# Two token-mixing layers with squared-ReLU MLPs and normalisation over 512 tokens

A Trainium2 kernel in raw Bass, and a series of changes to it. Each change is traced through the code, then its result is given.

The kernel streams 94 weight chunks through two slots: the sync engine loads `w_raw`, the scalar engine copies it to `w_hi`, and GPSIMD subtracts to get `w_lo`, ordered by `raw_loaded`, `hi_done` and `lo_done`. The tensor engine forms each GEMM tile from three partial products in PSUM and counts it in `gemm_done`; the readers count it back in `gemm_evac0` and `gemm_evac1` by tile parity. Most tiles alternate between banks 0 and 1, while the six in `SIDE_BY_SIDE` have banks 4 and 5 through `gb`. In the second mixing layer the list `ORDER1` interleaves weight slices, chunk recurrences, convolution taps and post-processing, and the scalar, tensor and vector engines have their own handlers for the steps that concern them. Named semaphores carry every dependency between engines.

## The inputs

The reference program's inputs, by name, type and shape:

~~~text
x: float32 [1, 512, 1024]
norm_mix: float32 [2, 1024]
norm_ffn: float32 [2, 1024]
w_up: float32 [2, 1024, 4096]
w_down: float32 [2, 4096, 1024]
norm_final: float32 [1024]
even_w_in: float32 [1, 1024, 2576]
even_w_out: float32 [1, 1024, 1024]
gla_w_alpha2: float32 [1, 16, 256]
gla_b_alpha: float32 [1, 256]
gla_norm: float32 [1, 512]
sgu_ln_g: float32 [1, 512]
sgu_ln_b: float32 [1, 512]
sgu_w: float32 [1, 4, 128, 128]
sgu_b: float32 [1, 4, 128]
odd_w_in: float32 [1, 1024, 2720]
odd_w_out: float32 [1, 1024, 1024]
rwkv_mu: float32 [1, 1696]
rwkv_w0: float32 [1, 512]
rwkv_w2: float32 [1, 32, 512]
rwkv_a0: float32 [1, 512]
rwkv_a2: float32 [1, 32, 512]
rwkv_g2: float32 [1, 96, 512]
rwkv_k_k: float32 [1, 512]
rwkv_k_a: float32 [1, 512]
rwkv_r_k: float32 [1, 8, 64]
rwkv_gn_g: float32 [1, 512]
rwkv_gn_b: float32 [1, 512]
conv_w: float32 [1, 31, 512]
conv_b: float32 [1, 512]
conv_ln_g: float32 [1, 512]
conv_ln_b: float32 [1, 512]
~~~

## The kernel

This version passes the check below. Parts that the changes do not touch are left out, as marked.

~~~python
import concourse.bass as bass
from concourse import mybir
from contextlib import ExitStack
import numpy as np
D = 1024
SEQ = 512
FF = 4 * D
P = 128
KD = D // P
TT = SEQ // P
GLA_CHUNK = 64
RW_CHUNK = 128
TAPS = 31
CT = 4
HALF_K = FF // 2 // P
EXP_HALF = float(np.exp(-0.5))
LEVELS = 7
MIX0 = [1, 4, 4, 2, 2, 4, 4, 4, 4, 4, 4]
MIX1 = [2] * 11
OUTP = [2] * 4
MLPC = ([2] * 8 + [1] * 8) * 2
TILES = MIX0 + OUTP + MLPC + MIX1 + OUTP + MLPC
CHUNKS = len(TILES)
ROWS = [0, 2, 4, 3, 14, 15, 5, 7, 6, 1, 16, 17, 8, 10, 9, 18, 19, 11, 13, 12, 20, 21]
FIRST_TILE = [sum(TILES[:n]) for n in range(CHUNKS + 1)]
# ... lines 26 to 30 left out
COLS = {}
# ... lines 32 to 36 left out
NCOL = sum(n for _, n in COLS.values())
MSRC, MCOLS = {}, {}
# ... lines 39 to 42 left out
NSRC = sum(n for _, n in MSRC.values())
NMASK = sum(n for _, n in MCOLS.values())
def build(nc, xT_in, weights, cols_in, mats_in, masks_in, sgu_ln_in, sgu_w_in, alpha_w_in, low_w_in, out):
    f32, f32r, u8 = mybir.dt.float32, mybir.dt.float32r, mybir.dt.uint8
    ALU, ACT, AX = mybir.AluOpType, mybir.ActivationFunctionType, mybir.AxisListType
    MUL, ADD, SUB = ALU.mult, ALU.add, ALU.subtract
    ctx = ExitStack()
    with ctx:
        def tensors(stack):
            def sb(name, shape, dt=f32):
                return stack.enter_context(nc.sbuf_tensor(name, shape, dt))
            return sb
# ... lines 55 to 67 left out
        IDENT, ONES, BLK = mats[:, 0, :], mats[:, 1, :], mats[:, 2, :]
        EPS_RMS, EPS_LN, EPS_GN, ONE = (eps[:, i:i + 1] for i in range(4))
        def col(name, i=0):
            at = COLS[name][0] + i
            return cols[:, at:at + 1]
        def mask(name, a=0, b=512):
            at = MCOLS[name][0]
            return masks[:, at + a:at + b]
# ... lines 76 to 91 left out
        with ExitStack() as own:
# ... lines 93 to 113 left out
            S = sb("S", [P, 8, 2, P])
# ... lines 115 to 123 left out
        with ExitStack() as own:
            sb = tensors(own)
            AR = sb("AR", [P, 2, TT, 2, P])
# ... lines 127 to 132 left out
            SC = sb("SC", [P, 8, 512])
            X = sb("X", [P, 8, P])
            XT = sb("XT", [P, 8, P])
            TX = sb("TX", [P, 8, P])
# ... lines 137 to 154 left out
            G = sb("G", [P, P])
            U = sb("U", [P, P])
# ... lines 157 to 161 left out
        ps = ctx.enter_context(nc.psum_tensor("ps", [P, 8, 512], f32))
        def bank(b, a=0, c=512):
            return ps[:, b, a:c]
        def as2(ap, B):
            return ap.rearrange("p (q b) -> p q b", b=B)
        sems = {}
        def s(name):
            if name not in sems:
                sems[name] = ctx.enter_context(nc.semaphore(name))
            return sems[name]
        block = ctx.enter_context(nc.Block())
        def half_of(t, b, B, side):
            v = t[:, :, :].rearrange("p y (q h b) -> p (y q) h b", h=2, b=B)
            q = P // (2 * B)
            return v[:, 4 * b * q:4 * (b + 1) * q, side, :]
        def half_of_one(t, yy, B, side):
            return t[:, yy, :].rearrange("p (q h b) -> p q h b", h=2, b=B)[:, :, side, :]
        SIDE_BY_SIDE = [FIRST_TILE[n] + t for n in (N_MLP0, N_MIX1, N_MLP1) for t in range(2)]
        def gb(g):
            return 4 + g % 2 if g in SIDE_BY_SIDE else g % 2
        def freed(g):
            return s(f"gemm_evac{g % 2}"), g // 2 - (1 if g - 2 in SIDE_BY_SIDE else 0)
        def evacuated(g, i=0):
            return s(f"gemm_evac{g % 2}"), g // 2 + 1 + i
        NORMS = ["norm_mix0", "norm_ffn0", "norm_mix1", "norm_ffn1", "norm_final"]
# ... lines 187 to 205 left out
        TOK = {"v": (v_tok, 1), "sv": (sv, 5), "u": (u_tok, 7), "g": (g_tok, 9)}
        def quarters(tiles):
            return [("slice", t, q) for t in tiles for q in range(4)]
        def taps_in(c, counts):
            ends = [sum(counts[:i + 1]) for i in range(len(counts))]
            return [[("taps", c, e - n, e)] if n else [] for n, e in zip(counts, ends)]
        ORDER1 = [("slice", t, q) for q in range(4) for t in (0, 2)] + quarters([4])[:2] + [("zw", 0)] \
            + quarters([4])[2:3] + [("za", 0), ("decay_v", 0, 0), ("ksq", 0)] \
            + [("decay", 0, 1), ("decay_v", 0, 1)] + quarters([4])[3:] + [("ks", 0), ("ks_v", 0), ("decay", 0, 2)] \
            + [("decay_v", 0, 2)] + quarters([3]) + [("dyn", 0, 0)] + quarters([14]) \
            + [("dyn", 0, 1)] + quarters([15])[:3] + [("bonus", 0), ("slice", 15, 3)]
        FILL = {0: [5, 7, 6, 1, 16, 17], 1: [8, 10, 9, 18, 19], 2: [11, 13, 12], 3: [20, 21]}
        SCORE_N = {0: [1] * 6, 1: [1] * 6, 2: [1, 1, 1, 1, 0, 1], 3: [2, 2, 1, 1, 1, 1]}
        LEVEL_N = {0: [1] * 6, 1: [1] * 6, 2: [1, 1, 1, 1, 0, 0], 3: [0] * 6}
        STATE_N = {0: [2, 1] * 4, 1: [1] * 8, 2: [1, 0, 1, 0, 1, 0, 0, 0], 3: [0] * 8}
        LEVEL_TAPS = {0: [5, 5, 2, 4, 1, 2, 3], 1: [5, 5, 2, 2, 1, 1, 3], 2: [5, 5, 2, 2, 1, 1, 3],
                      3: [1, 3, 5, 2, 5, 4, 5]}
        for c in range(CT):
            gaps = quarters(FILL[c])
            def fill(n):
                took = gaps[:n]
                del gaps[:n]
                return took
            left = TAPS - sum(LEVEL_TAPS[c])
            taps = taps_in(c, LEVEL_TAPS[c] + ([left, 0, 0, 0] if c == 3 else
                                               [0, left // 2, left - left // 2, 0]))
            mid, end, late = [[] for _ in range(LEVELS)], [[] for _ in range(LEVELS)], []
            if c:
                for i, lv in enumerate((1, 2, 3, 6)):
                    mid[lv] += [("post", c - 1, i)]
                    end[lv] += [("post_v", c - 1, i)]
            if c + 1 < CT:
                mid[1] += [("zw", c + 1)]
                mid[2] += [("za", c + 1)]
                end[2] += [("decay_v", c + 1, 0)]
                mid[3] += [("decay", c + 1, 1), ("ksq", c + 1)]
                end[3] += [("decay_v", c + 1, 1)]
                mid[4] += [("ks", c + 1), ("decay", c + 1, 2)]
                end[4] += [("ks_v", c + 1), ("decay_v", c + 1, 2)]
                end[5] += [("dyn", c + 1, 0)]
                late += [("dyn", c + 1, 1)]
            for i in range(6):
                ORDER1 += [("scores", c, i)] + fill(SCORE_N[c][i])
            ORDER1 += taps[0]
            for lv in range(1, LEVELS):
                ORDER1 += [("tx", c, lv, 0), ("tx", c, lv, 1)] + mid[lv] + fill(LEVEL_N[c][lv - 1])
                ORDER1 += [("dx", c, lv, 0), ("dx", c, lv, 1)] + end[lv] + taps[lv]
            for n in range(TT):
                ORDER1 += [("g", c, n)] + fill(STATE_N[c][2 * n]) + [("u", c, n)] + fill(STATE_N[c][2 * n + 1])
                ORDER1 += [("st", c, n)] + (late if n == 0 else [])
                if c + 1 < CT and n == (3 if c == 2 else 2):
                    ORDER1 += [("bonus", c + 1)]
                ORDER1 += taps[LEVELS + n]
                if c == CT - 1 and n < 3:
                    ORDER1 += [("m", n)]
                if c == CT - 1 and n >= 1:
                    ORDER1 += [("conv_ln", n - 1)]
            ORDER1 += [("ysb", c)]
        ORDER1 += [("conv_ln", 3), ("post", CT - 1, 0), ("post_v", CT - 1, 0), ("conv_ln", 4), ("post", CT - 1, 1),
                   ("out", 0, 0, 3), ("post", CT - 1, 2), ("out", 1, 0, 3), ("conv_ln", 5), ("post_v", CT - 1, 2),
                   ("post", CT - 1, 3), ("post_v", CT - 1, 3), ("m", 3), ("m", 4), ("m", 5), ("m", 6), ("m", 7)]
        ORDER1 += [("out", 0, 3, 7), ("out", 1, 3, 7), ("out", 0, 7, 8), ("out", 1, 7, 8)]
        M_TILES = [0, 1, 2, 4, 5, 6, 7, 3]
        POS1 = {t: i for i, t in enumerate(ROWS)}
        RKV = ["k", "v", "r"]
        def g1(t):
            return FIRST_TILE[N_MIX1] + POS1[t]
# ... lines 273 to 288 left out
        def mu_col(t):
            if t < 2:
                return col("mu_low", t)
            return col("mu_" + RKV[(t - 2) % 3], (t - 2) // 3)
        @block.sync
        def _(sp):
            for k in range(0, KD, 2):
                sp.dma_start(x[:, k, :], xT_in[:, k, :]).then_inc(s(f"x_loaded{k}"), 16)
            for n in range(2):
                sp.dma_start(w_raw[:, n, :], weights[n, :, :]).then_inc(s(f"raw_loaded{n}"), 16)
            sp.dma_start(masks_f[:, :], masks_in).then_inc(s("masks_loaded"), 16)
            sp.dma_start(low_w[:, :, :], low_w_in).then_inc(s("low_w_loaded"), 16)
            sp.wait_ge(s("lo_done"), 1)
            sp.dma_start(w_raw[:, 0, :], weights[2, :, :]).then_inc(s("raw_loaded0"), 16)
            sp.wait_ge(s("h_ready"), KD)
            sp.wait_ge(s("mask_bytes"), len(MSRC))
            sp.dma_start(alpha_w[:, :], alpha_w_in).then_inc(s("alpha_w_loaded"), 16)
            sp.dma_start(sgu_ln[:, :, :], sgu_ln_in).then_inc(s("sgu_ln_loaded"), 16)
            sp.dma_start(sgu_w[:, :, :], sgu_w_in).then_inc(s("sgu_w_loaded"), 16)
            sp.wait_ge(s("lo_done"), 2)
            sp.dma_start(w_raw[:, 1, :], weights[3, :, :]).then_inc(s("raw_loaded1"), 16)
            with sp.Fori(2, CHUNKS // 2) as n:
                for j in range(2):
                    sp.wait_ge(s("lo_done"), 2 * n + (j - 1))
                    sp.dma_start(w_raw[:, j, :], weights[bass.ds(2 * n + j, 1), :, :].rearrange("a p n -> (a p) n"))\
                      .then_inc(s(f"raw_loaded{j}"), 16)
            for k in range(KD):
                sp.wait_ge(s("out_ready"), k + 1)
                sp.dma_start(out[:, k, :], x[:, k, :]).then_inc(s("stored"), 16)
            sp.wait_ge(s("stored"), 16 * KD)
        @block.gpsimd
        def _(pool):
            for k in range(3, KD, 2):
                pool.wait_ge(s("sq_odd"), k // 2 + 1)
                if k > 3:
                    pool.wait_ge(s("odd_sum"), k // 2 - 1)
                pool.tensor_tensor(x_sq[:, 1, :], x_sq[:, 1, :], x_sq[:, k, :], ADD).then_inc(s("odd_sum"), 1)
            with pool.Fori(0, CHUNKS // 2) as n:
                for j in range(2):
                    pool.wait_ge(s("hi_done"), 2 * n + (j + 1))
                    pool.tensor_tensor(w_lo[:, j, :], w_raw[:, j, :], w_hi[:, j, :].bitcast(f32), SUB)\
                        .then_inc(s("lo_done"), 1)
        @block.scalar
        def _(act):
            def cut_hi(n, i=None, j=0):
                it = 0 if i is None else i
                act.wait_ge(s(f"raw_loaded{n % 2}"), it * 16 + 16 * (n // 2 + 1))
                if n >= 2:
                    act.wait_ge(s("gemm_done"), it * j + FIRST_TILE[n - 1])
                act.activation(w_hi[:, n % 2, :], w_raw[:, n % 2, :], ACT.Copy).then_inc(s("hi_done"), 1)
            def load_sqrt(m):
                act.activation(early[:, m:m + 1], EPS_RMS, ACT.Sqrt)
            def norm(m):
                act.wait_ge(s("stat_done"), m + 1)
                act.activation(rms[:, :].rearrange("p (t n) -> p t n", n=1), ps[:, 2:6, 0:1], ACT.Sqrt, bias=EPS_RMS, scale=1.0 / D).then_inc(s("std_done"), 1)
                if m == 4:
                    return
                if m == 0:
                    cut_hi(1)
                for k in range(KD):
                    act.wait_ge(s("hf_done"), 8 * m + k + 1)
                    act.activation(h_hi[:, k, :], hf[:, k % 3, :], ACT.Copy).then_inc(s("h_hi_done"), 1)
            def mlp(layer):
                n0 = N_MLP1 if layer else N_MLP0
                for half in range(2):
                    nu, nd = n0 + 16 * half, n0 + 16 * half + 8
                    r0 = (2 * layer + half) * 16
                    if half == 0:
                        for u in range(4):
                            g = FIRST_TILE[nu] + u
                            act.wait_ge(s("gemm_done"), g + 1)
                            if u >= 2:
                                act.wait_ge(s("fhi_done"), r0 + u - 1)
                                act.wait_ge(s("fsq_done"), r0 + u - 1)
                            act.activation(relu[:, g % 2, :], bank(gb(g)), ACT.Relu).then_inc(s("relu_done"), 1)
                            if u % 2:
                                cut_hi(nu + 2 + u // 2)
                    with act.Fori(1 - half, 4) as i:
                        for j in range(2):
                            for t in range(2):
                                g = FIRST_TILE[nu] + 2 * j + t
                                act.wait_ge(s("gemm_done"), i * 4 + (g + 1))
                                act.activation(relu[:, g % 2, :], bank(g % 2), ACT.Relu).then_inc(s("relu_done"), 1)
                            if j == 0:
                                cut_hi_loop(nu + 2, i, 4)
                            else:
                                cut_hi_loop(nu + 3, i, 4)
                    last = layer == 1 and half == 1
                    with act.Fori(0, 3 if last else 4) as i:
                        for j in range(2):
                            cut_hi_loop(nd + 2 + j, i, 2)
            def cut_hi_loop(n, i, per):
                act.wait_ge(s(f"raw_loaded{n % 2}"), i * 16 + 16 * (n // 2 + 1))
                act.wait_ge(s("gemm_done"), i * per + FIRST_TILE[n - 1])
                act.activation(w_hi[:, n % 2, :], w_raw[:, n % 2, :], ACT.Copy).then_inc(s("hi_done"), 1)
            for k in range(1, KD, 2):
# ... lines 385 to 389 left out
            for k in range(1, KD, 2):
                act.wait_ge(s(f"x_loaded{k}"), 16)
                act.activation(x_sq[:, k, :], x[:, k, :], ACT.Square).then_inc(s("sq_odd"), 1)
            cut_hi(0)
            act.wait_ge(s("cols_loaded"), 16)
            norm(0)
            def alpha():
                act.wait_ge(s("gemm_done"), 1)
                act.activation(alrT[:, :], ps[0:16, 0, :], ACT.Copy).then_inc(s("gemm_evac0"), 1)
                cut_hi(2)
# ... lines 400 to 411 left out
            def logb():
                for c in range(2):
                    act.wait_ge(s("bsum_done"), 2 * c + 1)
                    act.activation(e_neg[:, c, :], bsum[:, c, :], ACT.Exp, scale=-1.0 / 16).then_inc(s("eneg_done"), 1)
                    act.activation(e_pos[:, c, :], bsum[:, c, :], ACT.Exp, scale=1.0 / 16).then_inc(s("epos_done"), 1)
                    act.wait_ge(s("bsum_done"), 2 * c + 2)
                    act.activation(e_end[:, c, :], zb[:, c, :], ACT.Exp, scale=1.0 / 16).then_inc(s("eend_done"), 1)
            def tok(kind, half, t):
                dst, n = TOK[kind]
                n += half
                g = FIRST_TILE[n] + t
                act.wait_ge(s("gemm_done"), g + 1)
                fn = {"v": ACT.Copy, "sv": ACT.Gelu_apprx_tanh, "u": ACT.Gelu_apprx_tanh, "g": ACT.Silu}[kind]
                act.activation(dst[:, t, 256 * half:256 * half + 256], bank(g % 2, 0, 256), fn)\
# ... lines 426 to 428 left out
            def kq(kind, c):
                if c == 1:
                    cut_hi((3 if kind == "k" else 4) + 2)
            def ktok_(c):
                act.wait_ge(s("ktr_done"), c + 1)
                act.activation(k_tok[:, 2 * c:2 * c + 2, :], bank(4 + c).rearrange("p (t n) -> p t n", n=256),
                               ACT.Copy).then_inc(s("ktok_done"), 1)
            def ln(t):
                act.wait_ge(s("ln_mv_done"), t + 1)
                act.activation(ln_sd[:, t:t + 1], ln_mv[:, t, 1:2], ACT.Sqrt, bias=EPS_LN).then_inc(s("ln_sd_done"), 1)
# ... lines 439 to 446 left out
            def m_hi(kk, b, count, scale=1.0):
                act.wait_ge(s("mtr_done"), count)
                act.activation(h_hi[:, kk, :], bank(b), ACT.Copy, scale=scale).then_inc(s("m_hi_done"), 1)
# ... lines 450 to 465 left out
            def slice_(t, q):
                if q != 3:
                    return
                g = g1(t)
                act.wait_ge(s("gemm_done"), g + 1)
                if t < 14:
                    i = [u for u in ROWS if u < 14].index(t)
                    act.wait_ge(s("zeroed"), 1)
                    if i >= 2:
                        act.wait_ge(s("dsh_done"), i - 1)
                    act.activation(psh[:, i % 2, 1:SEQ + 1], bank(gb(g)), ACT.Copy).then_inc(s("psh_done"), 1)
                    if t == 0:
                        act.wait_ge(*evacuated(g))
# ... lines 479 to 486 left out
            def cut(n, part):
                if part == 0:
                    act.wait_ge(s(f"raw_loaded{n % 2}"), 16 * (n // 2 + 1))
                    act.wait_ge(s("gemm_done"), FIRST_TILE[n - 1])
                at = slice(512 * part, 512 * part + 512)
                i = act.activation(w_hi[:, n % 2, at], w_raw[:, n % 2, at], ACT.Copy)
                if part == 3:
                    i.then_inc(s("hi_done"), 1)
            def zw(c):
                act.wait_ge(s("zw_done"), c + 1)
                if c:
                    act.wait_ge(s("rk_done"), c)
                act.activation(t_a[:, :], bank(6), ACT.Sigmoid, bias=col("w0", c)).then_inc(s("sw_done"), 1)
            def za(c):
                act.wait_ge(s("za_done"), c + 1)
                act.activation(t_e[:, :], bank(6), ACT.Sigmoid, bias=col("a0", c)).then_inc(s("a_done"), 1)
            def decay(c, i):
                if i == 1:
                    act.wait_ge(s("cum_step"), 2 * c + 1)
                    act.activation(emid[:, c % 2, :], t_b[:, 63:SEQ:P], ACT.Exp, scale=-EXP_HALF).then_inc(s("emid_done"), 1)
                    act.wait_ge(s("cum_step"), 2 * c + 2)
                    act.activation(t_d[:, :], t_c[:, :], ACT.Exp, scale=-EXP_HALF).then_inc(s("ep_done"), 1)
                if i == 2:
                    act.wait_ge(s("ca_done"), c + 1)
                    act.activation(t_b[:, :], t_b[:, :], ACT.Exp, scale=-EXP_HALF).then_inc(s("ea_done"), 1)
                    act.wait_ge(s("ep_done"), c + 1)
                    act.activation(t_c[:, :], t_c[:, :], ACT.Exp, scale=EXP_HALF).then_inc(s("en_done"), 1)
            def ksq(c):
                act.wait_ge(*evacuated(g1(2 + 3 * c)))
                act.activation(t_f[:, :], kx[:, :], ACT.Square, scale=col("k_k", c)).then_inc(s("ksq_done"), 1)
            def ks(c):
                act.wait_ge(s("ksum_done"), c + 1)
                act.activation(t_f[:, :], bank(6), ACT.Sqrt).then_inc(s("knorm_done"), 1)
# ... lines 520 to 530 left out
            def tx(c, lv, b):
                B = 1 << lv
                at = (c * 6 + lv - 1) * 2 + b
                act.wait_ge(s("tx_mm"), at + 1)
                act.activation(half_of(TX, b, B, 0), as2(bank(2 + b, 0, 256), B), ACT.Copy)\
                   .then_inc(s("tx_done"), 1)
            def g_(c, n):
                act.wait_ge(s("g_mm"), 4 * c + n + 1)
                act.activation(G[:, :].rearrange("p (a n) -> p a n", a=2), ps[:, 2:4, 0:64], ACT.Copy).then_inc(s("g_done"), 1)
            def u_(c, n):
                act.wait_ge(s("u_mm"), 4 * c + n + 1)
                act.activation(U[:, :], bank(2, 128, 256), ACT.Copy).then_inc(s("u_done"), 1)
            def ysb(c):
                act.wait_ge(s("y_mm"), 4 * c + 4)
                if c:
                    act.wait_ge(s("ym_done"), c)
                act.activation(y[:, :], bank(7), ACT.Copy).then_inc(s("y_sb"), 1)
            def post(c, i):
                if i == 1:
                    act.wait_ge(s("yc_done"), c + 1)
                    act.activation(ysq[:, :], y[:, :], ACT.Square).then_inc(s("ysq_done"), 1)
                if i == 2:
                    act.wait_ge(s("yvar_mm"), c + 1)
                    act.activation(ysq[:, :], bank(7), ACT.Sqrt, bias=EPS_GN, scale=1.0 / 64).then_inc(s("ysd_done"), 1)
                if i == 3:
                    act.wait_ge(s("yn_done"), c + 1)
                    act.activation(y[:, :], y[:, :], ACT.Identity, bias=col("gn_b", c), scale=col("gn_g", c))\
                       .then_inc(s("yg_done"), 1)
            def conv_ln(i):
                if i == 1:
                    for c in range(CT):
                        act.wait_ge(s("cc_done"), c + 1)
                        act.activation((t_a, t_b, t_d, t_e)[c][:, :], cv[:, c, :], ACT.Square).then_inc(s("csq_done"), 1)
                if i == 2:
                    act.wait_ge(s("cvar_mm"), CT)
                    act.activation(t_c[:, :], bank(5), ACT.Sqrt, bias=EPS_LN, scale=1.0 / 512).then_inc(s("csd_done"), 1)
                if i == 5:
                    for c in range(CT):
                        act.wait_ge(s("cn_done"), c + 1)
                        act.activation(cv[:, c, :], cv[:, c, :], ACT.Silu, bias=col("ln_b", c), scale=col("ln_g", c))\
                           .then_inc(s("cs_done"), 1)
            def m(i):
                k = M_TILES[i]
                act.wait_ge(s("gemm_done"), FIRST_TILE[N_OUT1])
                if k < CT:
                    act.wait_ge(s("ym_done"), k + 1)
                else:
                    act.wait_ge(s("cs_done"), k - CT + 1)
                act.activation(h_hi[:, k, :], ym[:, k, :] if k < CT else cv[:, k - CT, :], ACT.Copy)\
                   .then_inc(s("m_hi_done"), 1)
            steps = {"slice": slice_, "cut": cut, "zw": zw, "za": za, "decay": decay, "ksq": ksq, "ks": ks,
                     "scores": scores, "tx": tx, "g": g_, "u": u_, "ysb": ysb, "post": post, "conv_ln": conv_ln,
                     "m": m}
            for name, *a in ORDER1:
                if name in steps:
                    steps[name](*a)
            for n in range(N_OUT1, N_MLP1):
                if n == N_MLP1 - 1:
                    load_sqrt(3)
                cut_hi(n + 2)
            norm(3)
            mlp(1)
            norm(4)
        @block.tensor
        def _(pe):
            def cuts(slot, blk, k, m_hi_, m_lo_):
                a, b = w_hi[:, slot, blk * P:blk * P + P], w_lo[:, slot, blk * P:blk * P + P]
                return ((a, m_hi_), (a, m_lo_), (b, m_hi_))
            def tile(g, slot, t, ks, hi, lo, i=0, per=0, q=None, wait_k=None):
                K = len(ks)
                lot = range(K) if q is None else range(q * K // 4, (q + 1) * K // 4)
                for k in lot:
                    if wait_k is not None:
                        pe.wait_ge(*wait_k(k))
                    for m, (w, r) in enumerate(cuts(slot, t * K + k, k, hi[:, k, :], lo[:, k, :])):
                        if k == 0 and m == 0:
                            if not isinstance(i, int):
                                pe.wait_ge(s(f"gemm_evac{g % 2}"), per * i + g // 2)
                            elif g >= 2:
                                pe.wait_ge(*freed(g))
                        mm = pe.matmul(bank(gb(g) if isinstance(i, int) else g % 2), w, r, start=(k == 0 and m == 0), stop=(k == K - 1 and m == 2))
                if lot[-1] == K - 1:
                    mm.then_inc(s("gemm_done"), 1)
            def token_sums(src, start, stop):
                for t in range(TT):
                    mm = pe.matmul(ps[:, 2 + t, 0:1], src[:, t * P:t * P + P], ONES[:, 0:1], start=start, stop=stop)
                return mm
            def stat(m):
                if m:
                    pe.wait_ge(s("ssq_step"), 8 * m)
                    token_sums(ssq, True, False)
                    pe.wait_ge(s("xsq_done"), 8 * m)
                    token_sums(xsq, False, True).then_inc(s("stat_done"), 1)
# ... lines 624 to 632 left out
            def mlp(layer):
                n0 = N_MLP1 if layer else N_MLP0
                m = 2 * layer + 1
                for half in range(2):
                    nu, nd = n0 + 16 * half, n0 + 16 * half + 8
                    gu, gd = FIRST_TILE[nu], FIRST_TILE[nd]
                    def first_up(wait_k):
                        pe.wait_ge(s("lo_done"), nu + 1)
                        for k in range(KD):
                            pe.wait_ge(*wait_k(k))
                            for t in range(2):
                                if k == 0:
                                    pe.wait_ge(*freed(gu + t))
                                for m_, (w, r) in enumerate(cuts(nu % 2, t * KD + k, k, h_hi[:, k, :], h_lo[:, k, :])):
                                    mm = pe.matmul(bank(gb(gu + t)), w, r, start=(k == 0 and m_ == 0),
                                                   stop=(k == KD - 1 and m_ == 2))
                                if k == KD - 1:
                                    mm.then_inc(s("gemm_done"), 1)
                    def up(i, j, wait_k=None):
                        pe.wait_ge(s("lo_done"), 2 * i + (nu + j + 1))
                        for t in range(2):
                            tile(gu + 2 * j + t, (nu + j) % 2, t, range(KD), h_hi, h_lo, i, 2,
                                 wait_k=wait_k if t == 0 else None)
                    if half == 0:
                        first_up(lambda k: (s("h_ready"), 8 * m + k + 1))
                        up(0, 1)
                        start = 1
# ... lines 660 to 665 left out
                    for j in range(2):
                        pe.wait_ge(s("lo_done"), nd + j + 1)
                        pe.wait_ge(s("relu_done"), relus - 1 + j)
                        for k in range(HALF_K):
                            if j == 0:
                                pe.wait_ge(*evacuated(gd - HALF_K + k))
                            for m_, (w, r) in enumerate(cuts((nd + j) % 2, k, k, f_hi[:, k, :], f_lo[:, k, :])):
                                mm = pe.matmul(bank((gd + j) % 2), w, r, start=(k == 0 and m_ == 0),
                                               stop=(k == HALF_K - 1 and m_ == 2))
                        mm.then_inc(s("gemm_done"), 1)
                    with pe.Fori(1, 4) as i:
                        for j in range(2):
                            pe.wait_ge(s("lo_done"), 2 * i + (nd + j + 1))
                            tile(gd + j, (nd + j) % 2, 0, range(HALF_K), f_hi, f_lo, i, 1)
            def out_proj(n0, n1, ready):
                for n in range(n0, n1):
                    pe.wait_ge(s("lo_done"), n + 1)
                    for t in range(2):
                        tile(FIRST_TILE[n] + t, n % 2, t, range(KD), h_hi, h_lo,
                             wait_k=ready if n == n0 and t == 0 else None)
            pe.wait_ge(s("mats_loaded"), 16)
            stat(0)
            def alpha():
                pe.wait_ge(s("lo_done"), 1)
                tile(0, 0, 0, range(KD), h_hi, h_lo, wait_k=lambda k: (s("h_ready"), k + 1))
            def loga():
                pe.wait_ge(s("alpha_w_loaded"), 16)
                pe.wait_ge(s("gemm_evac0"), 1)
                for c in range(2):
                    pe.matmul(bank(2 + c), alpha_w[:, c * P:c * P + P], alrT[:, :], start=True, stop=True)\
                      .then_inc(s("z_done"), 1)
            def tok(kind, half, t):
                n = TOK[kind][1] + half
                if t == 0:
                    pe.wait_ge(s("lo_done"), n + 1)
                g = FIRST_TILE[n] + t
                if g >= 2:
                    pe.wait_ge(*freed(g))
                for k in range(KD):
                    hh, hl = h_hi[:, k, t * P:t * P + P], h_lo[:, k, t * P:t * P + P]
                    wh, wl = w_hi[:, n % 2, k * 256:k * 256 + 256], w_lo[:, n % 2, k * 256:k * 256 + 256]
                    for m, (a, b) in enumerate(((hh, wh), (hh, wl), (hl, wh))):
                        mm = pe.matmul(bank(g % 2, 0, 256), a, b, start=(k == 0 and m == 0), stop=(k == KD - 1 and m == 2))
                mm.then_inc(s("gemm_done"), 1)
            def kq(n, c):
                if c == 0:
                    pe.wait_ge(s("lo_done"), n + 1)
                tile(FIRST_TILE[n] + c, n % 2, c, range(KD), h_hi, h_lo)
# ... lines 714 to 721 left out
            def att_(t):
                pe.wait_ge(*evacuated(FIRST_TILE[5] - 1))
                if t:
                    pe.wait_ge(s("att_done"), t)
# ... lines 726 to 774 left out
            def m_tr(src, i, b, count):
                for t in range(TT):
                    mm = pe.transpose(bank(b, P * t, P * t + P), src[:, t, P * i:P * i + P], IDENT)
                mm.then_inc(s("mtr_done"), 1)
# ... lines 779 to 806 left out
            def zw(c):
                pe.wait_ge(s("low_w_loaded"), 16)
                pe.wait_ge(s("low_act"), 1)
                if c:
                    pe.wait_ge(s("score_done"), 8 * c)
                pe.matmul(bank(6), low_w[0:32, 0, c * P:c * P + P], low0[0:32, :], start=True, stop=True)\
                  .then_inc(s("zw_done"), 1)
            def za(c):
                pe.wait_ge(s("sw_done"), c + 1)
                pe.matmul(bank(6), low_w[32:64, 0, c * P:c * P + P], low0[32:64, :], start=True, stop=True)\
                  .then_inc(s("za_done"), 1)
            def ks(c):
                pe.wait_ge(s("ksq_done"), c + 1)
                pe.wait_ge(s("a_done"), c + 1)
                pe.matmul(bank(6), BLK, t_f[:, :], start=True, stop=True).then_inc(s("ksum_done"), 1)
            def bonus(c):
                pe.wait_ge(s("rk_done"), c + 1)
                pe.wait_ge(s("knorm_done"), c + 1)
                pe.matmul(bank(6), BLK, rx[:, :], start=True, stop=True).then_inc(s("bonus_mm"), 1)
# ... lines 826 to 857 left out
            def tx(c, lv, b):
                B = 1 << lv
# ... lines 860 to 862 left out
                else:
                    pe.wait_ge(s("xt_upd"), (6 * c + lv - 2) * 2 + b + 1)
                for yy in range(4 * b, 4 * b + 4):
                    mm = pe.matmul(as2(bank(2 + b, 64 * (yy % 4), 64 * (yy % 4) + 64), B), SC[:, yy, 0:P], half_of_one(X, yy, B, 0),
                                   start=True, stop=True)
                mm.then_inc(s("tx_mm"), 1)
            def dx(c, lv, b):
                B = 1 << lv
                pe.wait_ge(s("tx_done"), (6 * c + lv - 1) * 2 + b + 1)
                for yy in range(4 * b, 4 * b + 4):
                    if lv < LEVELS - 1:
# ... lines 874 to 894 left out
            def u_(c, n):
                pe.wait_ge(s("g_done"), 4 * c + n + 1)
                for h2 in range(2):
                    mm = pe.matmul(bank(2, 128 + 64 * h2, 192 + 64 * h2), XT[:, 2 * n + h2, :], G[:, 64 * h2:64 * h2 + 64],
                                   start=True, stop=True)
                mm.then_inc(s("u_mm"), 1)
# ... lines 901 to 932 left out
            def conv_ln(i):
                if i == 0:
                    for c in range(CT):
                        pe.wait_ge(s("tap_done"), TAPS * (c + 1))
                        mm = pe.matmul(bank(4), ONES, cv[:, c, :], start=(c == 0), stop=(c == CT - 1))
                    mm.then_inc(s("cmean_mm"), 1)
                if i == 2:
                    for c in range(CT):
                        pe.wait_ge(s("csq_done"), c + 1)
                        pe.matmul(bank(5), ONES, (t_a, t_b, t_d, t_e)[c][:, :], start=(c == 0), stop=(c == CT - 1))\
                          .then_inc(s("cvar_mm"), 1)
            def out_(t, a, b):
                n, g = N_OUT1, FIRST_TILE[N_OUT1] + t
                if a == 0:
                    pe.wait_ge(s("lo_done"), n + 1)
                    pe.wait_ge(*freed(g))
                for i in range(a, b):
                    k = M_TILES[i]
# ... lines 951 to 953 left out
                if b == KD:
                    mm.then_inc(s("gemm_done"), 1)
            steps = {"slice": slice_, "zw": zw, "za": za, "ks": ks, "bonus": bonus, "scores": scores, "tx": tx,
                     "dx": dx, "g": g_, "u": u_, "st": st, "post": post, "conv_ln": conv_ln, "out": out_}
# ... lines 958 to 965 left out
        def _(dve):
            tt, stt, ts = dve.tensor_tensor, dve.scalar_tensor_tensor, dve.tensor_scalar
            F = lambda ap: ap.bitcast(f32)
            def norm(m):
# ... lines 970 to 979 left out
                def lo(k):
                    dve.wait_ge(s("h_hi_done"), 8 * m + k + 1)
                    tt(h_lo[:, k, :], hf[:, k % 3, :], F(h_hi[:, k, :]), SUB).then_inc(s("h_ready"), 1)
                for k in range(KD):
                    if k >= 3:
                        dve.wait_ge(s("h_ready"), 8 * m + k - 2)
                    stt(hf[:, k % 3, :], x[:, k, :], col(NORMS[m], k), bank(6), MUL, MUL).then_inc(s("hf_done"), 1)
                    if k:
                        lo(k - 1)
                lo(KD - 1)
            def residual(n0, m):
                dve.wait_ge(s("gemm_done"), FIRST_TILE[n0] + 1)
                dve.memset(ssq[:, :], 0.0).then_inc(s("ssq_step"), 1)
                for k in range(KD):
                    g = FIRST_TILE[n0] + k
                    dve.wait_ge(s("gemm_done"), g + 1)
                    tt(x[:, k, :], x[:, k, :], bank(g % 2), ADD).then_inc(s(f"gemm_evac{g % 2}"), 1)
                    dve.wait_ge(*evacuated(g))
# ... lines 998 to 1003 left out
            def mlp(layer):
                n0 = N_MLP1 if layer else N_MLP0
                m = 2 * layer + 2
                for half in range(2):
# ... lines 1008 to 1010 left out
                    with dve.Fori(0, 4) as i:
                        for c in range(4):
                            g = gu + c
                            dve.wait_ge(s("relu_done"), 4 * i + (r0 + c + 1))
                            tt(f_hi[:, bass.ds(4 * i + c, 1), :].rearrange("p a n -> p (a n)"), relu[:, g % 2, :],
                               relu[:, g % 2, :], MUL).then_inc(s("fhi_done"), 1)
                            sm, v = evacuated(g - 1)
                            dve.wait_ge(sm, 2 * i + v)
                            tt(f_sq[:, :], relu[:, g % 2, :], relu[:, g % 2, :], MUL).then_inc(s("fsq_done"), 1)
                            dve.wait_ge(s("fhi_done"), 4 * i + (r0 + c + 1))
                            dve.wait_ge(s("fsq_done"), 4 * i + (r0 + c + 1))
                            tt(f_lo[:, bass.ds(4 * i + c, 1), :].rearrange("p a n -> p (a n)"), f_sq[:, :],
                               F(f_hi[:, bass.ds(4 * i + c, 1), :].rearrange("p a n -> p (a n)")), SUB)\
# ... lines 1024 to 1026 left out
                    def add(i, j):
                        g = gd + j
                        xk = x[:, bass.ds(2 * i + j, 1), :].rearrange("p a n -> p (a n)")
                        dve.wait_ge(s("gemm_done"), 2 * i + (g + 1))
                        tt(xk, xk, bank(g % 2), ADD).then_inc(s(f"gemm_evac{g % 2}"), 1)
                        if half == 1:
# ... lines 1033 to 1036 left out
                    def add_squares(i, j):
                        dve.wait_ge(s("xsq_done"), 2 * i + (8 * (m - 1) + j + 1))
                        tt(ssq[:, :], ssq[:, :], xsq[:, :], ADD).then_inc(s("ssq_step"), 1)
# ... lines 1040 to 1066 left out
            dve.wait_ge(s("h_ready"), KD)
            dve.wait_ge(s("mask_bytes"), len(MSRC))
            dve.memset(att[:, :, :], 0.0).then_inc(s("att_zero"), 1)
            dve.memset(sgu_wm[:, :, :], 0.0).then_inc(s("att_zero"), 1)
# ... lines 1071 to 1087 left out
            def k_(c):
                g = FIRST_TILE[3] + c
                dve.wait_ge(s("gemm_done"), g + 1)
                dve.wait_ge(s("eend_done"), c + 1)
                tt(k_st[:, c, :], e_end[:, c, :], bank(g % 2), MUL).then_inc(s("kst_done"), 1)
                tt(k_dec[:, c, :], e_neg[:, c, :], bank(g % 2), MUL).then_inc(s(f"gemm_evac{g % 2}"), 1)
            def q_(c):
                g = FIRST_TILE[4] + c
                dve.wait_ge(s("gemm_done"), g + 1)
                dve.wait_ge(s("epos_done"), c + 1)
                stt(q_dec[:, c, :], bank(g % 2), float(64 ** -0.5), e_pos[:, c, :], MUL, MUL)\
                    .then_inc(s(f"gemm_evac{g % 2}"), 1)
            def att_(t):
                dve.wait_ge(s("att_mm"), t + 1)
                if t >= 2:
                    dve.wait_ge(s("o_done"), t - 1)
                dve.copy_predicated(att[:, t % 2, 0:256], mask("gla", 0, 256), bank(6, 0, 256))
                dve.copy_predicated(att[:, t % 2, 256:512], mask("gla", 0, 256), bank(7, 0, 256))\
                   .then_inc(s("att_done"), 1)
# ... lines 1107 to 1268 left out
            def bonus(c):
                dve.wait_ge(s("bonus_mm"), c + 1)
                dve.wait_ge(*evacuated(g1(3 + 3 * c)))
                tt(ym[:, c, :], vT[:, :], bank(6), MUL).then_inc(s("bonus_done"), 1)
# ... lines 1273 to 1293 left out
            def dx(c, lv, b):
                B = 1 << lv
# ... lines 1296 to 1347 left out
            def conv_ln(i):
                if i == 1:
                    dve.wait_ge(s("cmean_mm"), 1)
                    for c in range(CT):
                        stt(cv[:, c, :], bank(4), -1.0 / 512, cv[:, c, :], MUL, ADD).then_inc(s("cc_done"), 1)
                if i == 3:
                    dve.wait_ge(s("csd_done"), 1)
                    dve.reciprocal(t_c[:, :], t_c[:, :]).then_inc(s("crs_done"), 1)
                if i == 4:
                    dve.wait_ge(s("crs_done"), 1)
                    for c in range(CT):
                        tt(cv[:, c, :], cv[:, c, :], t_c[:, :], MUL).then_inc(s("cn_done"), 1)
            def m(i):
                k = M_TILES[i]
                dve.wait_ge(s("m_hi_done"), KD + i + 1)
                src = ym[:, k, :] if k < CT else cv[:, k - CT, :]
                tt(h_lo[:, k, :], src, F(h_hi[:, k, :]), SUB).then_inc(s("m_lo_done"), 1)
# ... lines 1365 to 1373 left out
def _both(w, a, b):
    t = np.stack([w[:, a], w[:, b]])
    return t.reshape(2, KD, P, P).transpose(2, 0, 1, 3).reshape(P, 2048)
def _tok(w, c0):
    return w[:, c0:c0 + 256].reshape(KD, P, 256).transpose(1, 0, 2).reshape(P, 2048)
def _down(w, half, d):
    r = HALF_K * P
    return w[half * r:(half + 1) * r, d * P:d * P + P].reshape(HALF_K, P, P).transpose(1, 0, 2).reshape(P, 2048)
def _weights(i):
    R = lambda c: list(range(c, c + P))
# ... lines 1384 to 1389 left out
    def rest(w_out, up, down):
        r = [_both(w_out, R(256 * n), R(256 * n + 128)) for n in range(4)]
        for half in range(2):
            r += [_both(up, R(2048 * half + 256 * n), R(2048 * half + 256 * n + 128)) for n in range(8)]
            r += [_down(down, half, d) for d in range(KD)]
        return r
# ... lines 1396 to 1409 left out
    def put(name, v):
        at, n = COLS[name]
        c[:, at:at + n] = v
# ... lines 1413 to 1428 left out
def _masks():
    p, t = np.arange(P)[:, None], np.arange(P)[None, :]
    m = np.zeros((P, NSRC), np.float32)
    def put(name, v):
        at, n = MSRC[name]
        m[:, at:at + n] = v
# ... lines 1435 to 1438 left out
    for lv in range(LEVELS):
        B = 1 << lv
# ... lines 1441 to 1444 left out
def kernel(**inputs):
# ... lines 1446 to 1458 left out
    args = [nc.dram_tensor("in_" + k, a.shape, mybir.dt.from_np(a.dtype), kind="ExternalInput").ap()
            for k, a in arrays.items()]
    args.append(nc.dram_tensor("outT", (P, KD, SEQ), mybir.dt.float32, kind="ExternalOutput").ap())
# ... lines 1462 to 1465 left out
~~~

## The check

Each version is built for the chip and then run in the instruction-level simulator with its race detector on. The run must end, and the outputs must be finite and agree with the reference within bounds. A version can fail by a data race (a PSUM bank conflict among them), a semaphore race, a deadlock, NaN or inf, wrong values, a read of memory that it has not written, or a refusal by the build. The simulator fills memory that was never written with NaN and refuses most reads of bytes that still belong to an earlier tile.

## Change 1, to the kernel above

~~~diff
--- before.py
+++ after.py
@@ -604,11 +604,9 @@
                         pe.wait_ge(*wait_k(k))
                     for m, (w, r) in enumerate(cuts(slot, t * K + k, k, hi[:, k, :], lo[:, k, :])):
                         if k == 0 and m == 0:
-                            if not isinstance(i, int):
+                            if not isinstance(i, int) or g >= 2:
                                 pe.wait_ge(s(f"gemm_evac{g % 2}"), per * i + g // 2)
-                            elif g >= 2:
-                                pe.wait_ge(*freed(g))
-                        mm = pe.matmul(bank(gb(g) if isinstance(i, int) else g % 2), w, r, start=(k == 0 and m == 0), stop=(k == K - 1 and m == 2))
+                        mm = pe.matmul(bank(g % 2), w, r, start=(k == 0 and m == 0), stop=(k == K - 1 and m == 2))
                 if lot[-1] == K - 1:
                     mm.then_inc(s("gemm_done"), 1)
             def token_sums(src, start, stop):
@@ -644,7 +642,7 @@
                                 if k == 0:
                                     pe.wait_ge(*freed(gu + t))
                                 for m_, (w, r) in enumerate(cuts(nu % 2, t * KD + k, k, h_hi[:, k, :], h_lo[:, k, :])):
-                                    mm = pe.matmul(bank(gb(gu + t)), w, r, start=(k == 0 and m_ == 0),
+                                    mm = pe.matmul(bank((gu + t) % 2), w, r, start=(k == 0 and m_ == 0),
                                                    stop=(k == KD - 1 and m_ == 2))
                                 if k == KD - 1:
                                     mm.then_inc(s("gemm_done"), 1)
~~~

The tensor engine now writes every GEMM tile into `bank(g % 2)`, and `tile` waits for the full `g // 2` count of `gemm_evac` in place of `freed(g)`. Two things are to be checked: whether every reader of the `SIDE_BY_SIDE` tiles takes its data from the bank that the matmuls fill, and whether the `gemm_evac` waits cover the last read of that bank without blocking the streams that raise them.

`SIDE_BY_SIDE` lists tiles 45, 46, 93, 94, 123 and 124, and `gb(g)` still maps them to `4 + g % 2`. Of the bank choices, the diff changes only those of the matmul outputs. In `mlp(0)`, `first_up` now fills bank 1 with tile 45 and bank 0 with tile 46. The scalar engine waits for `gemm_done` of 46 and runs `act.activation(relu[:, g % 2, :], bank(gb(g)), ACT.Relu)`, where `gb(45)` is 5; tile 46 is read from bank 4. `slice_` reads tiles 93 and 94 through `bank(gb(g))` too. Those banks hold older data, the full width that `ktok_` once read as `bank(4 + c)`, so the operand is finite but unrelated.

Each parity counts one evacuation per tile, so `g // 2` covers every earlier tile of the bank: tile 47 waits for 23, which includes tile 45. `first_up` finishes tiles 45 and 46 before that wait, so their reader is not held up.

The waits hold, but the vector engine squares the ReLU of stale PSUM into `f_hi`, and wrong sums enter `x`.

Verdict: it gives wrong values.

Result: the version gave wrong values.

~~~text
output 0 (1, 512, 1024): relative error 1.397e+00 (under 2e-2 is asked for); farthest at (0, 258, 351): -3.6122233867645264 for 3.0447030067443848
~~~

## Change 2, to the kernel above

~~~diff
--- before.py
+++ after.py
@@ -218,7 +218,7 @@
         SCORE_N = {0: [1] * 6, 1: [1] * 6, 2: [1, 1, 1, 1, 0, 1], 3: [2, 2, 1, 1, 1, 1]}
         LEVEL_N = {0: [1] * 6, 1: [1] * 6, 2: [1, 1, 1, 1, 0, 0], 3: [0] * 6}
         STATE_N = {0: [2, 1] * 4, 1: [1] * 8, 2: [1, 0, 1, 0, 1, 0, 0, 0], 3: [0] * 8}
-        LEVEL_TAPS = {0: [5, 5, 2, 4, 1, 2, 3], 1: [5, 5, 2, 2, 1, 1, 3], 2: [5, 5, 2, 2, 1, 1, 3],
+        LEVEL_TAPS = {0: [5, 5, 2, 4, 1, 2, 3], 1: [5, 5, 2, 1, 1, 2, 3], 2: [5, 5, 2, 1, 1, 2, 3],
                       3: [1, 3, 5, 2, 5, 4, 5]}
         for c in range(CT):
             gaps = quarters(FILL[c])
@@ -252,6 +252,8 @@
                 ORDER1 += [("dx", c, lv, 0), ("dx", c, lv, 1)] + end[lv] + taps[lv]
             for n in range(TT):
                 ORDER1 += [("g", c, n)] + fill(STATE_N[c][2 * n]) + [("u", c, n)] + fill(STATE_N[c][2 * n + 1])
+                if c == CT - 1 and n == 3:
+                    ORDER1 += [("conv_sq",)]
                 ORDER1 += [("st", c, n)] + (late if n == 0 else [])
                 if c + 1 < CT and n == (3 if c == 2 else 2):
                     ORDER1 += [("bonus", c + 1)]
@@ -556,11 +558,11 @@
                     act.wait_ge(s("yn_done"), c + 1)
                     act.activation(y[:, :], y[:, :], ACT.Identity, bias=col("gn_b", c), scale=col("gn_g", c))\
                        .then_inc(s("yg_done"), 1)
+            def conv_sq():
+                for c in range(CT):
+                    act.wait_ge(s("cc_done"), c + 1)
+                    act.activation((t_a, t_b, t_d, t_e)[c][:, :], cv[:, c, :], ACT.Square).then_inc(s("csq_done"), 1)
             def conv_ln(i):
-                if i == 1:
-                    for c in range(CT):
-                        act.wait_ge(s("cc_done"), c + 1)
-                        act.activation((t_a, t_b, t_d, t_e)[c][:, :], cv[:, c, :], ACT.Square).then_inc(s("csq_done"), 1)
                 if i == 2:
                     act.wait_ge(s("cvar_mm"), CT)
                     act.activation(t_c[:, :], bank(5), ACT.Sqrt, bias=EPS_LN, scale=1.0 / 512).then_inc(s("csd_done"), 1)
@@ -580,7 +582,7 @@
                    .then_inc(s("m_hi_done"), 1)
             steps = {"slice": slice_, "cut": cut, "zw": zw, "za": za, "decay": decay, "ksq": ksq, "ks": ks,
                      "scores": scores, "tx": tx, "g": g_, "u": u_, "ysb": ysb, "post": post, "conv_ln": conv_ln,
-                     "m": m}
+                     "conv_sq": conv_sq, "m": m}
             for name, *a in ORDER1:
                 if name in steps:
                     steps[name](*a)
~~~

The scalar engine's squares of `cv` move from `conv_ln(1)` into a new step `conv_sq` before the last `st`, and one convolution tap moves from level 3 to level 5 in chunks 1 and 2. Two things are to be checked: whether each chunk's tap ranges still cover all `TAPS` in order, and whether `conv_sq` stands after the steps raising `cc_done` and before the matmuls waiting for `csq_done`.

The counts for chunks 1 and 2 become `[5, 5, 2, 1, 1, 2, 3]`, still 19, so `left` stays 12 and the state steps get 6 and 6. `taps_in` gives the ends 5, 10, 12, 13, 14, 16, 19, 25, 31: adjoining ranges from 0 to `TAPS`. Taps 13 and 14 each come one level later, no level loses its step, and `tap_done` still reaches 31 per chunk.

In chunk 3, `conv_ln(1)` follows `st` of n = 2, `conv_sq` follows `u` of n = 3, and `conv_ln(2)` follows the last `st`. The vector engine's `conv_ln(1)`, which raises `cc_done` four times, is therefore listed ahead, and the tensor engine's waits on `csq_done` behind. The scalar steps now ahead of the squares, `g_` and `u_` of n = 3, wait on `g_mm` and `u_mm`; the squares feed neither.

The `cc_done` waits moved with the squares. `cv` is next multiplied in `conv_ln(4)`, behind `crs_done`, `csd_done`, `cvar_mm` and thus all four `csq_done`. The order holds from end to end.

Verdict: it passes the check.

Result: the version passed the check.

## Change 3, on top of change 2

~~~diff
--- before.py
+++ after.py
@@ -316,8 +316,9 @@
                       .then_inc(s(f"raw_loaded{j}"), 16)
             for k in range(KD):
                 sp.wait_ge(s("out_ready"), k + 1)
-                sp.dma_start(out[:, k, :], x[:, k, :]).then_inc(s("stored"), 16)
-            sp.wait_ge(s("stored"), 16 * KD)
+                sp.dma_start(out[:, k, :], hf[:, k % 3, :]).then_inc(s(f"stored{k % 3}"), 16)
+            for r in range(3):
+                sp.wait_ge(s(f"stored{r}"), 16 * len(range(r, KD, 3)))
         @block.gpsimd
         def _(pool):
             for k in range(3, KD, 2):
@@ -355,17 +356,7 @@
                 for half in range(2):
                     nu, nd = n0 + 16 * half, n0 + 16 * half + 8
                     r0 = (2 * layer + half) * 16
-                    if half == 0:
-                        for u in range(4):
-                            g = FIRST_TILE[nu] + u
-                            act.wait_ge(s("gemm_done"), g + 1)
-                            if u >= 2:
-                                act.wait_ge(s("fhi_done"), r0 + u - 1)
-                                act.wait_ge(s("fsq_done"), r0 + u - 1)
-                            act.activation(relu[:, g % 2, :], bank(gb(g)), ACT.Relu).then_inc(s("relu_done"), 1)
-                            if u % 2:
-                                cut_hi(nu + 2 + u // 2)
-                    with act.Fori(1 - half, 4) as i:
+                    with act.Fori(0, 4) as i:
                         for j in range(2):
                             for t in range(2):
                                 g = FIRST_TILE[nu] + 2 * j + t
~~~

The output DMAs now read `hf[:, k % 3, :]` under three `stored` semaphores, and the scalar engine's `mlp` runs all up tiles of both halves through one loop. Two things are to be checked: whether `hf` holds the final normalised row `k` from `out_ready` until its store completes, and whether the loop's `bank(g % 2)` is where the matmuls put each tile, with `relu` free for rewriting.

The version it starts from stores `x[:, k, :]` on `out_ready`. The diff points the store at `hf[:, k % 3, :]` and changes no vector-engine line, so the announced row is still the one in `x`. That is a fault although the counts fit: 3, 3 and 2 stores against waits of 48, 48 and 32. It lies at the very end, behind `norm(4)`.

In `mlp(0)` the tensor engine still writes tile 45 to `bank(gb(gu + t))`, bank 5, and tile 46 to bank 4. Tile 47 goes to bank 1, and `freed(47)` asks `gemm_evac1` for only 23 - 1 = 22, since tile 45 is in `SIDE_BY_SIDE`. So tile 47's matmuls follow at once.

The scalar loop at `i` = 0 waits for `gemm_done` of 46, which covers tile 45, then reads `bank(g % 2)`: bank 1. Nothing orders that read against tile 47's writes, and the Trainium skill's PSUM page says the hardware does not arbitrate. The dropped `fhi_done` and `fsq_done` waits also expose `relu`, but only from tile 47's Relu, after this read.

Verdict: it fails with a data race.

Result: the version failed with a data race.

~~~text
PsumBankConflict: PSUM bank conflict (core 0): Activation READ(ps) and the earlier PE WRITE(ps) both use PSUM bank 1, partitions 0-31, and nothing orders them: the earlier instruction is PE instruction #1330 and engine Activation is only synchronized with PE instructions through #1311. Two engines may not access one 2048-byte PSUM bank within the same 32-partition quadrant at the same time, reads included and whether or not their bytes overlap (here partitions 0-127 on PE and 0-127 on Activation): the bank is one single-ported RAM per partition and the hardware does not arbitrate. On trn2 the NEFF runs to completion and NRT reports TRAINIUM_NC_ERROR_TYPE_PSUM_COLLISION (NRT_EXEC_COMPLETED_WITH_ERR, code 1004), a colliding read can return corrupted data and a colliding Activation or DVE write is mostly dropped; measured for every pairing of a PE write, an Activation read or write and a DVE read or write in one block, clean across quadrants and across banks. Order the two with a semaphore wait, or put them on different banks. (neuron-cc's scheduler fences such pairs, in a pass concourse does not run; Tile serializes the accesses to each PSUM bank.)
[cut]
~~~

## Change 4, to the kernel above

~~~diff
--- before.py
+++ after.py
@@ -564,7 +564,7 @@
                 if i == 2:
                     act.wait_ge(s("cvar_mm"), CT)
                     act.activation(t_c[:, :], bank(5), ACT.Sqrt, bias=EPS_LN, scale=1.0 / 512).then_inc(s("csd_done"), 1)
-                if i == 5:
+                if i == 3:
                     for c in range(CT):
                         act.wait_ge(s("cn_done"), c + 1)
                         act.activation(cv[:, c, :], cv[:, c, :], ACT.Silu, bias=col("ln_b", c), scale=col("ln_g", c))\
~~~

The scalar engine's Silu over `cv` moves from its `conv_ln(5)` step to its `conv_ln(3)` step. Two things are to be checked: whether the vector engine can reach `conv_ln(4)` and raise `cn_done` without needing any scalar-engine step now queued behind the Silu, and whether each in-place Silu of `cv` stays ordered after the normalising multiply and before the reads that wait for `cs_done`.

After `ysb(3)` the list reads `conv_ln` 3, `post` 0, `post_v` 0, `conv_ln` 4, `post` 1. The scalar engine's `post` has branches for 1, 2 and 3 only, and its `conv_ln` has none for 4. So a Silu queued at `conv_ln(3)` passes no scalar work of `post` 0 or `conv_ln(4)`; the first `post` branch behind it is `post` 1, which waits for `yc_done`. The vector engine's `conv_ln(3)` needs `csd_done`, raised by the scalar engine's `conv_ln(2)`, ahead of `ysb(3)`. Its `conv_ln(4)` needs `crs_done`, raised by its own reciprocal. `y` for `post` 0 comes from `ysb(3)`, also ahead. `cn_done` therefore rises to 4 while the scalar queue stands at the Silu, and no circle forms.

Each Silu waits for `cn_done` of c + 1, so the product on row c has finished; the multiply still running works on another row. The reads of `cv` come in `m(3)` to `m(6)`, k = 4 to 7, after `cs_done` of 1 to 4 on the scalar engine and after `m_hi_done` on the vector engine. The in-place update stays between them.

Verdict: it passes the check.

Result: the version passed the check.
